# A change to a kernel

A Trainium2 kernel in Tile for eight cores. Each change is traced through the code before it is run; then its result is given, and at the end why.

## The inputs

From the reference program:

~~~python
D_MODEL = 1024
BATCH = 1
SEQ = 2048
DEPTH = 1
CHUNK = 64
HEAD_DIM = 64
N_HEADS_SB = 4
N_HEADS_CH = 8
CONV_CH = 256
CONV_WIDTH = 3
N_PREV_CHUNKS = 8
BAND = (N_PREV_CHUNKS + 1) * CHUNK
REL_CLIP = 128
Q_BLOCK = 128
D_SB = N_HEADS_SB * HEAD_DIM
D_CH = N_HEADS_CH * HEAD_DIM
D_MIX = D_SB + D_CH + CONV_CH
D_IN = 3 * D_SB + 3 * D_CH + 3 * CONV_CH
N_OUT_GROUPS = D_MIX // HEAD_DIM
D_FF = ((8 * D_MODEL // 3 + 255) // 256) * 256
EPS = 1e-6
kernel_name = "hybrid_stickbreak_chunkattn_shortconv_block"
_drawn_inputs = setup_float32
def setup_float32(seed: int = 0) -> dict:
    key = jax.random.key(0)
    ks = jax.random.split(key, 14)
    f32 = jnp.float32
    def gain(k, n):
        return 1.0 + 0.02 * jax.random.normal(k, (DEPTH, n), f32)
    return {
        "x": jax.random.normal(ks[0], (BATCH, SEQ, D_MODEL), f32),
        "attn_norm_w": gain(ks[1], D_MODEL),
        "w_in": jax.random.normal(ks[2], (DEPTH, D_MODEL, D_IN), f32) * D_MODEL ** -0.5,
        "q_norm_w": gain(ks[3], HEAD_DIM),
        "k_norm_w": gain(ks[4], HEAD_DIM),
        "rel_bias": 0.1 * jax.random.normal(ks[5], (DEPTH, N_HEADS_CH, 2 * REL_CLIP + 1), f32),
        "conv_w": jax.random.normal(ks[6], (DEPTH, CONV_WIDTH, CONV_CH), f32) * CONV_WIDTH ** -0.5,
        "out_norm_w": gain(ks[7], D_MIX),
        "w_out": jax.random.normal(ks[8], (DEPTH, D_MIX, D_MODEL), f32) * D_MIX ** -0.5,
        "ffn_norm_w": gain(ks[9], D_MODEL),
        "w_gate": jax.random.normal(ks[10], (DEPTH, D_MODEL, D_FF), f32) * D_MODEL ** -0.5,
        "w_up": jax.random.normal(ks[11], (DEPTH, D_MODEL, D_FF), f32) * D_MODEL ** -0.5,
        "w_down": jax.random.normal(ks[12], (DEPTH, D_FF, D_MODEL), f32) * D_FF ** -0.5,
    }
def setup_float32(seed=0):
    import zlib
    import numpy as np
    out = dict(_drawn_inputs(seed))
    spreads = {}
    factors = {'q_norm_w': 4.525,
     'k_norm_w': 5.723,
     'out_norm_w': 3.726,
     'ffn_norm_w': 5.106,
     'rel_bias': 3.528}
    for name, (base, spread) in spreads.items():
        noise = np.random.default_rng([zlib.crc32(name.encode()), seed]).standard_normal(out[name].shape)
        drawn = base * np.exp(spread * noise) if base else spread * noise
        out[name] = __import__('jax').numpy.asarray(drawn.astype(out[name].dtype))
    for name, factor in factors.items():
        out[name] = (out[name] * factor).astype(out[name].dtype)
    return out
def setup_inputs():
    return {k: jnp.asarray(v).astype(jnp.bfloat16) for k, v in setup_float32(0).items()}
~~~

## The kernel

This version passes the check below. Parts that the changes do not touch are left out, as marked.

~~~python
from contextlib import ExitStack
import numpy as np
import concourse.bass as bass
import concourse.tile as tile
from concourse import mybir
BF = mybir.dt.bfloat16
FP = mybir.dt.float32
HF = mybir.dt.float16
AF = mybir.ActivationFunctionType
OP = mybir.AluOpType
AX = mybir.AxisListType
EPS = 1e-6
GROUPS = [list(range(8))]
NEG = -30000.0
def input_shard_spec():
    return {"rel_bias": (None, ("core_a", "core_b", "hbm"), None)}
def kernel(tc, ins, outs):
    nc = tc.nc
    out = outs[0]
    pid = nc.sync.partition_id()
    pidg = nc.gpsimd.partition_id()
    def dep(after, before):
        tc.add_manual_dep(
            after.ins, before.ins.name,
            mybir.DependencyInfo(mybir.DependencyClass.NoSync, mybir.DependencyReason.DATA),
            reason="order",
        )
    state = {"load": None, "phase": []}
    def act_phase(name):
        ld = nc.scalar.preload_act_table_set(name)
        for i in state["phase"]:
            dep(ld, i)
        state["load"] = ld
        state["phase"] = [ld]
    def act(*a, **k):
        i = nc.scalar.activation(*a, **k)
        dep(i, state["load"])
        state["phase"].append(i)
        return i
    with (
# ... lines 41 to 44 left out
        tc.tile_pool(name="dram", bufs=1, space=bass.MemoryType.DRAM) as dp,
        tc.psum_pool(name="ps", bufs=1) as pp,
        tc.manual_schedule(engines={mybir.EngineType.PE, mybir.EngineType.Activation, mybir.EngineType.DVE}),
    ):
        g = nc.gpsimd
        v = nc.vector
        mm = nc.tensor.matmul
        KQ, V0, VW = 384, 384, 132
        MSG = KQ + 2 * VW
        def et(name, dt=FP):
            return pp.tile([128, 512 if dt == FP else 1024], dt, name=name, tag="e", bufs=6)
        def wide(name):
            return pp.tile([128, 1024], FP, name=name, tag="o", bufs=1)
        def rows(a):
            return a.rearrange("(r p) -> r p", p=128)
        onw = ins["out_norm_w"]
        prm0 = cp.tile([8, 128], BF, name="prm0")
        prm = cp.tile([32, 128], BF, name="prm")
        prh = cp.tile([1, 128], BF, name="prh")
        rbrow = cp.tile([1, 384], BF, name="rbrow")
        rbt = cp.tile([1, 384], BF, name="rbt")
        ident = cp.tile([128, 128], BF, name="ident")
        identh = cp.tile([128, 128], HF, name="identh")
        zer = cp.tile([128, 512], BF, name="zer")
        v.memset(zer[:], 0.0)
        v.memset(prm[:], 0.0)
        v.memset(rbt[:], 0.0)
        nc.scalar.dma_start(out=prm0[:], in_=rows(ins["attn_norm_w"][0, :]))
        nc.scalar.dma_start(out=prm[8:16, :], in_=rows(ins["ffn_norm_w"][0, :]))
        nc.scalar.dma_start(out=prm[16:24, :], in_=rows(onw[0, :]))
        nc.scalar.dma_start(out=prm[24:30, :], in_=ins["conv_w"][0].rearrange("w (r p) -> (w r) p", p=128))
        act_phase("natural_log_exp_and_others")
        x = ins["x"]
        xr = ap.tile([128, 2, 1024], BF, name="xr")
        for t in range(2):
            nc.sync.dma_start(out=xr[:, t, :], in_=x[0, bass.ds(pid * 256 + t * 128, 128), :])
        table = np.zeros((8, 128, 8), np.float32)
        for c in range(8):
            table[c, :, 0] = 1.0 if c > 0 else 0.0
            table[c, :, 1] = float(c % 2)
            table[c, :, 2] = 1.0 - float(c % 2)
# ... lines 86 to 91 left out
        ct = cp.tile([128, 8], FP, name="ct")
        xh = kp.tile([128, 1024], BF, name="xh", tag="b2", bufs=4)
        g.memset(ident[:], 0.0)
        g.affine_select(out=ident[:], in_=ident[:], pattern=[[-1, 128]], compare_op=OP.not_equal, fill=1.0, base=0, channel_multiplier=1)
        v.tensor_copy(out=identh[:], in_=ident[:])
        g.dma_start(out=ct[:], in_=tab[bass.ds(pidg, 1), :, :].rearrange("c p n -> (c p) n"))
        g.dma_start(out=rbrow[0:1, 0:257], in_=ins["rel_bias"][0, 0:1, :])
        g.dma_start(out=xh[0:2, :], in_=x[0, bass.ds((pidg * 256 + 2046) % 2048, 2), :])
        g.dma_start(out=prm[30:31, 0:64], in_=ins["q_norm_w"][0:1, :])
        g.dma_start(out=prm[30:31, 64:128], in_=ins["k_norm_w"][0:1, :])
        w_in = ins["w_in"][0].rearrange("(k p) n -> p k n", p=128)
        wi = {}
        def w8(shape, name):
            return wp.tile(shape, BF, name=name, tag="w8", bufs=9)
        def ldw(*parts):
            t = w8([128, 8, 512], "wi")
            o = 0
            for a, n in parts:
                nc.sync.dma_start(out=t[:, :, o:o + n], in_=w_in[:, :, a:a + n])
                for q in range(0, n, 64):
                    wi[a + q] = (t, o + q)
                o += n
        def wcol(k, c0, n):
            t, o = wi[c0]
            return t[:, k, o:o + n]
# ... lines 117 to 124 left out
        anti = cp.tile([128, 128], BF, name="anti")
        blk = cp.tile([128, 128], BF, name="blk")
        wm65 = cp.tile([65, 128], BF, name="wm65")
        negT = cp.tile([128, 128], HF, name="negT")
        dmask = kp.tile([128, 128], FP, name="dmask", tag="b2", bufs=4)
        farm = cp.tile([128, 64], BF, name="farm")
        fark = cp.tile([128, 64], BF, name="fark")
        cw = cp.tile([128, 144], HF, name="cw")
        H = cp.tile([128, 256], BF, name="H")
        def sel(t, base, pat, cm, cmp, fill):
            g.affine_select(out=t[:], in_=t[:], pattern=pat, compare_op=cmp, fill=fill, base=base, channel_multiplier=cm)
# ... lines 136 to 141 left out
        srcA = ap.tile([128, 8, MSG], HF, name="srcA", tag="t8a", bufs=1)
        recvA = ap.tile([128, 8, MSG], HF, name="recvA", tag="t11", bufs=1)
        qa = ap.tile([128, 2048], HF, name="qa")
        ka = ap.tile([128, 2048], HF, name="ka")
        mp = ap.tile([128, 16, 65], BF, name="mp")
        mx = cp.tile([128, 16], FP, name="mx")
        mxd = cp.tile([128, 16], FP, name="mxd")
# ... lines 149 to 163 left out
        for t in range(2):
            v.memset(srcA[:, :, V0 + t * VW + 64:V0 + t * VW + 65], 1.0)
            v.memset(srcA[:, :, V0 + t * VW + 129:V0 + t * VW + 132], 0.0)
        g.memset(qa[64:128, :], 0.0)
        g.memset(ka[64:128, :], 0.0)
        g.memset(ka[64:65, :], 1.0)
        cols = cp.tile([128, 40], FP, name="cols")
        nw = cp.tile([128, 8], FP, name="nw")
        pw = et("pw")
        def warm(n, cnt=512):
            for _ in range(n):
                mm(pw[:, 0:cnt], lhsT=zer[:, 0:128], rhs=zer[:, 0:cnt], start=True, stop=True)
        warm(12)
        pt = et("pt", BF)
        nc.tensor.transpose(pt[:, 0:8], prm0[:, :], ident[0:8, 0:8])
        v.tensor_copy(out=nw[:], in_=pt[:, 0:8])
        xT = ap.tile([128, 8, 258], HF, name="xT", tag="t4a", bufs=1)
        def rms_rows(src, n, d, tag):
            junk = kp.tile([128, 1024], BF, name="junk", tag="b2", bufs=4)
            st = kp.tile([128, 4], FP, name="st" + tag, bufs=4)
            act(junk[0:n, 0:d], src, AF.Square, accum_out=st[0:n, 0:1])
            act(st[0:n, 1:2], st[0:n, 0:1], AF.Ln, bias=EPS, scale=1.0 / d)
            act(st[0:n, 2:3], st[0:n, 1:2], AF.Exp, scale=-0.5)
            return st[0:n, 2:3]
        def bcol(c0, n, m):
            return cols[:, c0:c0 + n].unsqueeze(2).to_broadcast([128, n, m])
        xss = []
        for t in range(2):
            r = rms_rows(xr[:, t, :], 128, 1024, "x")
            xs = kp.tile([128, 1024], HF, name="xs", tag="b2", bufs=4)
            v.tensor_scalar(out=xs[:], in0=xr[:, t, :], scalar1=r, scalar2=None, op0=OP.mult)
            xss.append(xs)
        for t in range(2):
            px = et("px", HF)
            for k in range(8):
                nc.tensor.transpose(px[:, k * 128:(k + 1) * 128], xss[t][:, k * 128:(k + 1) * 128], identh[:])
            warm(3)
            nk = 8 if t == 0 else 4
            v.tensor_tensor(out=xT[:, 0:nk, t * 128:(t + 1) * 128], in0=px[:, 0:nk * 128].rearrange("p (k n) -> p k n", k=nk),
                            in1=nw[:, 0:nk].unsqueeze(2).to_broadcast([128, nk, 128]), op=OP.mult)
            for k in range(nk, 8):
                act(xT[:, k, t * 128:(t + 1) * 128], px[:, k * 128:(k + 1) * 128], AF.Copy, scale=nw[:, k:k + 1])
        v.tensor_copy(out=srcA[64:128, :, 0:256].rearrange("p s (i c) -> p s i c", i=2),
                      in_=ct[64:128, 5:7].unsqueeze(1).unsqueeze(3).to_broadcast([64, 8, 2, 128]))
        rbc = cp.tile([1, 1], FP, name="rbc")
        v.tensor_copy(out=rbc[:], in_=rbrow[0:1, 256:257])
        v.tensor_scalar(out=rbt[0:1, 0:257], in0=rbrow[0:1, 0:257], scalar1=rbc[:, 0:1], scalar2=None, op0=OP.subtract)
        rbd = dp.tile([1, 384], BF, name="rbd")
        nc.sync.dma_start(out=rbd[:], in_=rbt[:])
        rbv = rbd[:]
        nc.sync.dma_start(out=H[:], in_=bass.AP(rbv.tensor, rbv.offset + 1, [[1, 128], [1, 256]]))
        def mm2(po_, lo, c0, c1):
            for k in range(8):
                for half_, cc_ in ((0, c0), (1, c1)):
                    mm(po_[half_ * 64:half_ * 64 + 64, lo:lo + 256], lhsT=wcol(k, cc_, 64), rhs=xT[:, k, 0:256], start=(k == 0), stop=(k == 7))
        def mm1(po_, lo, c0):
            for k in range(8):
                mm(po_[:, lo:lo + 256], lhsT=wcol(k, c0, 128), rhs=xT[:, k, 0:256], start=(k == 0), stop=(k == 7))
# ... lines 222 to 231 left out
        for e in range(2):
            dst = sA5[:, :, e, :, 256:384]
            src = pq[e * 64:e * 64 + 64].rearrange("p (i u c) -> p i u c", i=2, u=2)
            if e == 0:
                v.tensor_scalar(out=dst, in0=src, scalar1=0.125, scalar2=None, op0=OP.mult)
            else:
                act(dst, src, AF.Copy, scale=0.125)
        def exchange(recv, src, acquire=None):
            with tc.collective(replica_groups=GROUPS, shared_outs=[recv], sems=1) as cc:
                inc = cc.remote_dma_broadcast_einops(recv, src, remote_sem=cc.sems[0], rearrange="R p S c -> S p R c")
                cc.wait_inc(cc.sems[0], inc, acquire=[recv])
        exchange(recvA[:, :, 0:KQ], srcA[:, :, 0:KQ])
        ptc = et("ptc", BF)
        nc.tensor.transpose(ptc[:, 0:32], prm[:, :], ident[0:32, 0:32])
        v.tensor_copy(out=cols[:, 0:32], in_=ptc[:, 0:32])
        wqk = cp.tile([128, 1], FP, name="wqk")
        v.tensor_scalar(out=wqk[0:64, :], in0=cols[0:64, 30:31], scalar1=0.125, scalar2=None, op0=OP.mult)
        v.tensor_copy(out=wqk[64:128, :], in_=cols[64:128, 30:31])
        srcB = ap.tile([128, 8, 256], HF, name="srcB", tag="t4b", bufs=1)
        recvB = ap.tile([128, 8, 256], HF, name="recvB")
        pend = []
        def qk_norm():
            pb_, sq_, p_ = pend.pop(0)
            pm = et("pm")
            mm(pm[:], lhsT=blk[:], rhs=sq_[:], start=True, stop=True)
            rs = kp.tile([128, 512], FP, name="rs", tag="rs", bufs=2)
            act(rs[:], pm[:], AF.Ln, bias=EPS)
            act(rs[:], rs[:], AF.Exp, scale=-0.5)
            v.scalar_tensor_tensor(out=srcB[:, p_ * 2:p_ * 2 + 2, :].rearrange("p s c -> p (s c)"), in0=pb_[:],
                                   scalar=wqk[:, 0:1], in1=rs[:], op0=OP.mult, op1=OP.mult)
        for piece in range(4):
            pb = et("pb")
            for s in range(2):
                S = piece * 2 + s
                mm2(pb, s * 256, 768 + 64 * S, 1280 + 64 * S)
            sq = kp.tile([128, 512], BF, name="sq", tag="P", bufs=5)
# ... lines 268 to 271 left out
            if piece == 0:
                rh = rms_rows(xh[0:2, :], 2, 1024, "h")
                xhs = kp.tile([2, 1024], HF, name="xhs", tag="b2", bufs=4)
# ... lines 275 to 277 left out
        for t in range(2):
# ... lines 279 to 282 left out
            if t == 0:
# ... lines 284 to 286 left out
                Me = cp.tile([128, 128], HF, name="Me")
                Mo = cp.tile([128, 128], HF, name="Mo")
                Ne = cp.tile([128, 128], BF, name="Ne")
                No = cp.tile([128, 128], BF, name="No")
                v.tensor_scalar(out=Me[:], in0=dmask[:], scalar1=ct[:, 2:3], scalar2=ct[:, 1:2], op0=OP.mult, op1=OP.add)
                v.tensor_scalar(out=Mo[:], in0=dmask[:], scalar1=ct[:, 1:2], scalar2=None, op0=OP.mult)
                v.tensor_scalar(out=Ne[:], in0=Me[:], scalar1=1.0, scalar2=-NEG, op0=OP.subtract, op1=OP.mult)
                v.tensor_scalar(out=No[:], in0=Mo[:], scalar1=1.0, scalar2=-NEG, op0=OP.subtract, op1=OP.mult)
                MM, NM = (Me, Mo), (Ne, No)
            v.tensor_copy(out=vt[t][:, :, 0:64], in_=pc_[:].rearrange("p (s d) -> p s d", s=8))
        sbs = ExitStack()
        sbp = sbs.enter_context(tc.sbuf_pool(name="sb", bufs=1))
        pC = wide("pC")
        for b in range(2):
            mm(pC[:, b * 512:(b + 1) * 512], lhsT=zer[:, 0:128], rhs=zer[:], start=True, stop=False)
        def kA(kb):
            return recvA[:, kb // 2, (kb % 2) * 128:(kb % 2) * 128 + 128]
        def qA(lo_j, hi_j):
            return recvA[:, lo_j:hi_j, 256:384]
        sp = {}
        cpend = []
        def carry():
            kb, lo_j, hi_j = cpend.pop(0)
            mm(pC[:, lo_j * 128:hi_j * 128], lhsT=cw[:, 16 - kb:144 - kb], rhs=sp[kb][:, (lo_j - kb // 2) * 128:(hi_j - kb // 2) * 128],
               start=False, stop=(kb == 0))
        def sb1(kb, lo_j, hi_j):
            j0 = kb // 2
            n = (hi_j - lo_j) * 128
            pz = et("pz")
            mm(pz[:, 0:n], lhsT=kA(kb), rhs=qA(lo_j, hi_j), start=True, stop=True)
            if kb not in sp:
                sp[kb] = sbp.tile([128, (8 - j0) * 128], HF, name=f"sp{kb}")
            o = (lo_j - j0) * 128
            act(sp[kb][:, o:o + n], pz[:, 0:n], AF.Softplus)
            if lo_j == j0:
                v.tensor_tensor(out=sp[kb][:, 0:128], in0=sp[kb][:, 0:128], in1=MM[kb % 2][:], op=OP.mult)
            cpend.append((kb, lo_j, hi_j))
            if len(cpend) > 2:
                carry()
        pieces = []
        for kb in range(15, -1, -1):
            j0 = kb // 2
            if j0 < 4:
                pieces += [(kb, 4, 8), (kb, j0, 4)]
            else:
                pieces += [(kb, j0, 8)]
        def sbn(n):
            for _ in range(n):
                if pieces:
                    sb1(*pieces.pop(0))
        sbn(2)
        pvs = et("pvs")
        for t in range(2):
            for k in range(8):
                mm(pvs[:, t * 256:(t + 1) * 256], lhsT=xT[:, k, t * 128:(t + 1) * 128], rhs=wcol(k, 512, 256), start=(k == 0), stop=(k == 7))
            v.tensor_copy(out=vt[t][:, :, 65:129].rearrange("p (h u) d -> p h u d", u=2),
                          in_=pvs[:, t * 256:(t + 1) * 256].rearrange("p (h d) -> p h d", h=4).unsqueeze(2).to_broadcast([128, 4, 2, 64]))
            sbn(2)
        exchange(recvA[:, :, V0:MSG], srcA[:, :, V0:MSG])
        ph = et("ph", HF)
        for k in range(8):
            nc.tensor.transpose(ph[:, 2 * k:2 * k + 2], xhs[:, k * 128:(k + 1) * 128], identh[0:2, 0:2])
        pth = et("pth", BF)
        nc.tensor.transpose(pth[:, 0:1], prh[:, :], ident[0:1, 0:1])
        v.tensor_tensor(out=xT[:, :, 256:258], in0=ph[:, 0:16].rearrange("p (k n) -> p k n", k=8),
                        in1=nw[:].unsqueeze(2).to_broadcast([128, 8, 2]), op=OP.mult)
        v.tensor_copy(out=cols[:, 31:32], in_=pth[:, 0:1])
        v.tensor_tensor(out=cols[0:64, 32:33], in0=cols[0:64, 31:32], in1=ct[0:64, 2:3], op=OP.mult)
        v.tensor_tensor(out=cols[0:64, 33:34], in0=cols[0:64, 31:32], in1=ct[0:64, 1:2], op=OP.mult)
        v.tensor_tensor(out=cols[64:128, 34:35], in0=cols[64:128, 31:32], in1=ct[64:128, 4:5], op=OP.mult)
        v.tensor_tensor(out=cols[64:128, 35:36], in0=cols[64:128, 31:32], in1=ct[64:128, 3:4], op=OP.mult)
        yc = ap.tile([128, 2, 256], BF, name="yc")
        sqc = kp.tile([128, 512], BF, name="sqc", tag="sqc", bufs=1)
        ycf = kp.tile([128, 512], FP, name="ycf", tag="ycf", bufs=1)
        hcs = {}
        def conv1(c):
# ... lines 363 to 366 left out
            gc = kp.tile([128, 258], FP, name="gc", tag="b2", bufs=4)
            act(gc[:], pg[:, 0:258], AF.Copy)
            hc = kp.tile([128, 258], FP, name="hc", tag="hc", bufs=1)
            v.tensor_tensor(out=hc[:, 2:258], in0=px_[:, 0:256], in1=gc[:, 0:256], op=OP.mult)
            v.scalar_tensor_tensor(out=hc[:, 0:2], in0=px_[:, 256:258], scalar=ct[:, 0:1], in1=gc[:, 256:258], op0=OP.mult, op1=OP.mult)
            cv = kp.tile([128, 256], FP, name="cv", tag="cv", bufs=1)
# ... lines 373 to 376 left out
        def conv2(c):
            pgb = et("pgb")
            for k in range(8):
                mm(pgb[:, 0:256], lhsT=wcol(k, 2304 + c * 128, 128), rhs=xT[:, k, 0:256], start=(k == 0), stop=(k == 7))
            v.tensor_tensor(out=ycf[:, c * 256:(c + 1) * 256], in0=pgb[:, 0:256], in1=hcs[c][:], op=OP.mult)
            act(sqc[:, c * 256:(c + 1) * 256], ycf[:, c * 256:(c + 1) * 256], AF.Square)
        mrow = []
        dg = {}
        def rowneg():
            q0 = mrow.pop(0)
            pr = et("pr")
            for i in range(4):
                mm(pr[0:65, i * 128:(i + 1) * 128], lhsT=mp[:, q0 + i, :], rhs=ident[:], start=True, stop=True)
            act(qa[64:65, q0 * 128:q0 * 128 + 512], pr[64:65, :], AF.Copy)
        def ch1(t):
            if t % 4 == 0:
                dg["d"] = et("pD")
            pD = dg["d"]
            d0 = (t % 4) * 128
            lo = max(0, t - 4)
            off = 4 - (t - lo)
            qt = qa[:, t * 128:(t + 1) * 128]
            if t > 0:
                pS = et("pS")
                mm(pS[:, off * 128:512], lhsT=qt, rhs=ka[:, lo * 128:t * 128], start=True, stop=False)
                if t >= 4:
                    mm(pS[:, 0:64], lhsT=ident[:], rhs=farm[:], start=False, stop=False)
                mm(pS[:, 384:512], lhsT=H[:, 128:256], rhs=anti[:], start=False, stop=True)
            mm(pD[:, d0:d0 + 128], lhsT=qt, rhs=ka[:, t * 128:(t + 1) * 128], start=True, stop=False)
            mm(pD[:, d0:d0 + 128], lhsT=H[:, 0:128], rhs=anti[:], start=False, stop=True)
            if t > 0:
                v.tensor_reduce(out=mx[:, t:t + 1], in_=pS[:, off * 128:512], axis=AX.X, op=OP.max, negate=True)
            if t % 4 == 3:
                q0 = t - 3
                v.tensor_reduce(out=mxd[:, q0:q0 + 4], in_=pD[:].rearrange("p (i c) -> p i c", i=4), axis=AX.X, op=OP.max, negate=True)
                v.tensor_tensor(out=mp[:, q0:q0 + 4, 64:65], in0=mx[:, q0:q0 + 4].unsqueeze(2), in1=mxd[:, q0:q0 + 4].unsqueeze(2), op=OP.min)
                mrow.append(q0)
            elif t % 4 == 1 and mrow:
                rowneg()
# ... lines 416 to 429 left out
        wo = wp.tile([128, 8, 1024], BF, name="wo")
# ... lines 431 to 434 left out
        fw = []
        for f2 in range(11):
# ... lines 437 to 440 left out
            nc.sync.dma_start(out=t[:, :, 1, :], in_=wuv[:, :, f2 * 256:(f2 + 1) * 256])
            fw.append(t)
        wdv = ins["w_down"][0].rearrange("(k p) n -> p k n", p=128)
        wd = []
        for a in range(0, 22, 4):
            n = min(4, 22 - a)
            t = w8([128, 4, 1024], "wd")
            nc.sync.dma_start(out=t[:, 0:n, :], in_=wdv[:, a:a + n, :])
            wd.append(t)
        def split(b):
            cb = slice(b * 512, (b + 1) * 512)
            js = slice(b * 4, b * 4 + 4)
            tmp = kp.tile([128, 512], HF, name="ctmp", tag="P", bufs=5)
            act(recvA[64:80, js, 256:384], pC[64:80, cb].rearrange("p (j c) -> p j c", j=4), AF.Copy)
            act(tmp[96:112, :], pC[96:112, cb], AF.Copy)
            v.tensor_tensor(out=recvA[96:112, js, 256:384], in0=pC[96:112, cb].rearrange("p (j c) -> p j c", j=4),
                            in1=tmp[96:112, :].rearrange("p (j c) -> p j c", j=4), op=OP.subtract)
        srcC = ap.tile([128, 8, 256], BF, name="srcC", tag="t4a", bufs=1)
        recvC = ap.tile([128, 8, 256], BF, name="recvC")
        recvS = ap.tile([128, 8, 128], BF, name="recvS")
        srcS = ap.tile([128, 8, 128], BF, name="srcS")
        po = {}
        so = {}
        def chunk_item(gi, n_, kb, last):
            q0 = gi * 4
# ... lines 466 to 468 left out
            def front():
# ... lines 470 to 481 left out
                P = kp.tile([128, 512], HF, name="P", tag="P", bufs=5)
                act(P[:, 0:n], pT[:, 0:n], AF.Exp)
                return P
            def back(P):
                if n_ == 0:
                    po[gi] = et("po")
                mm(po[gi][0:65, c0:c0 + n], lhsT=recvA[:, kb // 2, V0 + (kb % 2) * VW:V0 + (kb % 2) * VW + 65], rhs=P[:, 0:n], start=(n_ == 0), stop=last)
                if last:
                    sqo = kp.tile([65, 512], BF, name="sqo", tag="sqo", bufs=2)
                    act(sqo[:], po[gi][0:65, :], AF.Square)
                    later.append([2, lambda: chunk_norm(gi, sqo)])
            return front, back
        def chunk_norm(gi, sqo):
            pmo = et("pmo")
            mm(pmo[:], lhsT=wm65[:], rhs=sqo[:], start=True, stop=True)
            rso = kp.tile([128, 512], FP, name="rso", tag="rs", bufs=2)
            act(rso[0:64, :], pmo[0:64, :], AF.Ln)
            act(rso[0:64, :], rso[0:64, :], AF.Exp, scale=-0.5)
            for e in range(2):
                v.scalar_tensor_tensor(out=srcC[e * 64:e * 64 + 64, gi * 2:gi * 2 + 2, :].rearrange("p s c -> p (s c)"), in0=po[gi][0:64, :],
                                       scalar=cols[0:64, 32 + e:33 + e], in1=rso[0:64, :], op0=OP.mult, op1=OP.mult)
            if gi == 3:
                exchange(recvC[:], srcC[:])
        def sb_item(kb, lo_j, hi_j):
            ob = lo_j * 128
            j0 = kb // 2
            ja = max(j0, lo_j)
            n = (hi_j - ja) * 128
            def front():
                pE = et("pE")
                mm(pE[:, 0:n], lhsT=kA(kb), rhs=qA(ja, hi_j), start=True, stop=False)
                if ja == j0:
                    mm(pE[:, 0:128], lhsT=ident[:], rhs=NM[kb % 2][:], start=False, stop=False)
                mm(pE[:, 0:n], lhsT=negT[:], rhs=sp[kb][:, (ja - j0) * 128:(hi_j - j0) * 128], start=False, stop=True)
                W = kp.tile([128, 512], HF, name="W", tag="P", bufs=5)
                act(W[:, 0:n], pE[:, 0:n], AF.Exp)
                return W
            def back(W):
                if "o" not in so:
                    so["o"] = wide("oS")
                oS = so["o"]
                if kb == 2 * hi_j - 1:
                    mm(oS[:, ob:ob + 512], lhsT=zer[:, 0:128], rhs=zer[:], start=True, stop=False)
                vb = V0 + (kb % 2) * VW + 1
                mm(oS[:, ja * 128:hi_j * 128], lhsT=recvA[:, kb // 2, vb:vb + 128], rhs=W[:, 0:n], start=False, stop=(kb == 0))
                if kb == 0:
                    b = lo_j // 4
                    cb = slice(b * 512, (b + 1) * 512)
                    sqs = kp.tile([128, 512], BF, name="sqs", tag="sqo", bufs=2)
                    act(sqs[:], oS[:, cb], AF.Square)
                    later.append([2, lambda: sb_norm(b, cb, sqs)])
            return front, back
        def sb_norm(b, cb, sqs):
            pms = et("pms")
            mm(pms[:], lhsT=blk[:], rhs=sqs[:], start=True, stop=True)
            rss = kp.tile([128, 512], FP, name="rss", tag="rs", bufs=2)
            act(rss[64:128, :], pms[64:128, :], AF.Ln, bias=EPS)
            act(rss[64:128, :], rss[64:128, :], AF.Exp, scale=-0.5)
            for e in range(2):
                v.scalar_tensor_tensor(out=srcS[e * 64:e * 64 + 64, b * 4:b * 4 + 4].rearrange("p s c -> p (s c)"), in0=so["o"][64:128, cb],
                                       scalar=cols[64:128, 34 + e:35 + e], in1=rss[64:128, :], op0=OP.mult, op1=OP.mult)
        def conv_norm():
            pmc = et("pmc")
            mm(pmc[:], lhsT=blk[:], rhs=sqc[:], start=True, stop=True)
            rsc = kp.tile([128, 512], FP, name="rsc", tag="rs", bufs=2)
            act(rsc[:], pmc[:], AF.Ln, bias=EPS)
            act(rsc[:], rsc[:], AF.Exp, scale=-0.5)
            for c in range(2):
                v.scalar_tensor_tensor(out=yc[:, c, :], in0=ycf[:, c * 256:(c + 1) * 256], scalar=cols[:, 22 + c:23 + c],
                                       in1=rsc[:, c * 256:(c + 1) * 256], op0=OP.mult, op1=OP.mult)
# ... lines 552 to 557 left out
        for kb in range(15, -1, -1):
            s1.append(sb_item(kb, 4, 8))
        for kb in range(7, -1, -1):
# ... lines 561 to 565 left out
        later = [[1, lambda: ch1(11)], [2, lambda: ch1(12)], [3, lambda: split(1)], [4, lambda: ch1(13)], [5, lambda: split(0)],
                 [6, lambda: ch1(14)], [7, lambda: ch1(15)], [9, rowneg], [11, conv_norm]]
        live = []
        while mrow:
            rowneg()
        def step():
            for l in later:
                l[0] -= 1
            while later and later[0][0] <= 0:
                later.pop(0)[1]()
# ... lines 576 to 583 left out
        yC = ap.tile([128, 4, 256], BF, name="yC")
        rC = recvC[:].rearrange("p (i e) c -> p i e c", e=2)
        v.tensor_tensor(out=yC[:], in0=rC[:, :, 0, :], in1=rC[:, :, 1, :], op=OP.add)
        py = {}
        for t in range(2):
# ... lines 589 to 594 left out
            for i, (l, w) in enumerate(passes):
                for b in range(2):
                    mm(py[t, b][:], lhsT=l, rhs=w[:, b * 512:(b + 1) * 512], start=(i == 0), stop=False)
                if t == 0 and i == 2:
                    while later:
                        later.pop(0)[1]()
        exchange(recvS[:], srcS[:])
        yS = ap.tile([128, 2, 256], BF, name="yS")
        rS = recvS[:].rearrange("p (i e t) c -> p i e t c", i=2, e=2)
        v.tensor_tensor(out=yS[:].rearrange("p i (t c) -> p i t c", t=2), in0=rS[:, :, 0, :, :], in1=rS[:, :, 1, :, :], op=OP.add)
        sbs.close()
        ffs = ExitStack()
        fp = ffs.enter_context(tc.sbuf_pool(name="ffn", bufs=2, reuse_waits="tile"))
        x1 = ap.tile([128, 2, 1024], FP, name="x1", tag="t8a", bufs=1)
        hT = ap.tile([128, 8, 256], BF, name="hT", tag="t4b", bufs=1)
        hss = []
        for t in range(2):
            tok = slice(t * 128, (t + 1) * 128)
            st = kp.tile([128, 4], FP, name="stf", bufs=2)
            for b in range(2):
                for i in range(2):
                    mm(py[t, b][:], lhsT=yS[:, i, tok], rhs=wo[:, i, b * 512:(b + 1) * 512], start=False, stop=(i == 1))
                junk = kp.tile([128, 512], BF, name="junkf", tag="P", bufs=5)
                act(junk[:], py[t, b][:], AF.Square, accum_out=st[:, b:b + 1])
            v.tensor_tensor(out=st[:, 2:3], in0=st[:, 0:1], in1=st[:, 1:2], op=OP.add)
            act(st[:, 2:3], st[:, 2:3], AF.Ln, bias=EPS, scale=1.0 / 1024)
            act(st[:, 3:4], st[:, 2:3], AF.Exp, scale=-0.5)
            hs = kp.tile([128, 1024], BF, name="hs", tag="b2", bufs=4)
            v.tensor_scalar(out=hs[:, 0:512], in0=py[t, 0][:], scalar1=st[:, 3:4], scalar2=None, op0=OP.mult)
            act(hs[:, 512:1024], py[t, 1][:], AF.Copy, scale=st[:, 3:4])
            hss.append(hs)
        pw = wide("pw2")
        warm(4)
        for t in range(2):
            hs = hss[t]
            for b in range(2):
                phx = et("phx", BF)
                for k in range(4):
                    nc.tensor.transpose(phx[:, k * 128:(k + 1) * 128], hs[:, b * 512 + k * 128:b * 512 + (k + 1) * 128], ident[:])
                v.tensor_tensor(out=hT[:, b * 4:b * 4 + 4, t * 128:(t + 1) * 128], in0=phx[:, 0:512].rearrange("p (k n) -> p k n", k=4),
                                in1=bcol(8 + b * 4, 4, 128), op=OP.mult)
            warm(4)
        for t in range(2):
            for b in range(2):
                v.tensor_copy(out=x1[:, t, b * 512:(b + 1) * 512], in_=py[t, b][:])
        act_phase("silu_and_others")
        aT = ap.tile([128, 22, 256], BF, name="aT", tag="t11", bufs=1)
        for f in range(22):
            pf = et("pf")
            for j in range(2):
                for k in range(8):
                    mm(pf[:, j * 256:(j + 1) * 256], lhsT=fw[f // 2][:, k, j, (f % 2) * 128:(f % 2) * 128 + 128], rhs=hT[:, k, :], start=(k == 0), stop=(k == 7))
            sg = kp.tile([128, 256], FP, name="sg", tag="rs", bufs=2)
            act(sg[:], pf[:, 0:256], AF.Silu)
            v.tensor_tensor(out=aT[:, f, :], in0=pf[:, 256:512], in1=sg[:], op=OP.mult)
        ov = out[0].rearrange("(r t p) n -> t p r n", r=8, t=2)
        for t in range(2):
            for b in range(2):
                pd = et("pd")
                for f in range(22):
                    mm(pd[:], lhsT=aT[:, f, t * 128:(t + 1) * 128], rhs=wd[f // 4][:, f % 4, b * 512:(b + 1) * 512], start=(f == 0), stop=(f == 21))
                yo = kp.tile([128, 512], BF, name="yo", tag="P", bufs=5)
                v.tensor_tensor(out=yo[:], in0=pd[:], in1=x1[:, t, b * 512:(b + 1) * 512], op=OP.add)
                ev = fp.tile([128, 8, 512], BF, name="ev", bufs=2)
                with tc.collective(replica_groups=GROUPS, shared_outs=[ev[:]], sems=1) as cc:
# ... lines 660 to 664 left out
~~~

## The check

Each version is built for the chip and then run in the instruction-level simulator with its race detector on. The run must end, and the outputs must be finite and agree with the reference within bounds. A version can fail by a data race, a semaphore race, a deadlock, NaN or inf, wrong values, a read of memory that it has not written, or a refusal by the build. The simulator fills memory that was never written with NaN and refuses most reads of bytes that still belong to an earlier tile. Tile gives a tile its slot at its first write; tiles of one tag take their slots in the order in which the code first writes them, while other ready work may be reordered; a deadlock over slots is found when the kernel is built. The race detector takes semaphore waits and drains, with what follows from them, as order. Queue order serves between TensorE's matmuls and transposes, except in the row-tile case below; on another engine it does not order a compute instruction's write after an earlier compute instruction's read, whatever the distance. It also counts as data races, when nothing orders them, two engines on one PSUM bank and 32-partition quadrant, reads included; two matmuls from different row tiles of one tiling mode into one bank and quadrant; and two Pool instructions in which different Q7 cores both read or both write the same 16 partitions, the cores being counted from each operand's start partition. A wait on an engine's compute instruction covers its earlier compute instructions. Most reads of SBUF or PSUM bytes last written under another tensor's name are refused, padding included.

## Change 1, to the kernel above

~~~diff
--- before.py
+++ after.py
@@ -53,12 +53,12 @@
         MSG = KQ + 2 * VW
         def et(name, dt=FP):
             return pp.tile([128, 512 if dt == FP else 1024], dt, name=name, tag="e", bufs=6)
-        def wide(name):
-            return pp.tile([128, 1024], FP, name=name, tag="o", bufs=1)
+        def ot(name):
+            return pp.tile([128, 512], FP, name=name, tag="o", bufs=2)
         def rows(a):
             return a.rearrange("(r p) -> r p", p=128)
         onw = ins["out_norm_w"]
-        prm0 = cp.tile([8, 128], BF, name="prm0")
+        prm0 = cp.tile([9, 128], BF, name="prm0")
         prm = cp.tile([32, 128], BF, name="prm")
         prh = cp.tile([1, 128], BF, name="prh")
         rbrow = cp.tile([1, 384], BF, name="rbrow")
@@ -69,10 +69,9 @@
         v.memset(zer[:], 0.0)
         v.memset(prm[:], 0.0)
         v.memset(rbt[:], 0.0)
-        nc.scalar.dma_start(out=prm0[:], in_=rows(ins["attn_norm_w"][0, :]))
-        nc.scalar.dma_start(out=prm[8:16, :], in_=rows(ins["ffn_norm_w"][0, :]))
-        nc.scalar.dma_start(out=prm[16:24, :], in_=rows(onw[0, :]))
-        nc.scalar.dma_start(out=prm[24:30, :], in_=ins["conv_w"][0].rearrange("w (r p) -> (w r) p", p=128))
+        nc.scalar.dma_start(out=prm0[0:8, :], in_=rows(ins["attn_norm_w"][0, :]))
+        nc.scalar.dma_start(out=prm0[8:9, 0:64], in_=ins["q_norm_w"][0:1, :])
+        nc.scalar.dma_start(out=prm0[8:9, 64:128], in_=ins["k_norm_w"][0:1, :])
         act_phase("natural_log_exp_and_others")
         x = ins["x"]
         xr = ap.tile([128, 2, 1024], BF, name="xr")
@@ -97,8 +96,9 @@
         g.dma_start(out=ct[:], in_=tab[bass.ds(pidg, 1), :, :].rearrange("c p n -> (c p) n"))
         g.dma_start(out=rbrow[0:1, 0:257], in_=ins["rel_bias"][0, 0:1, :])
         g.dma_start(out=xh[0:2, :], in_=x[0, bass.ds((pidg * 256 + 2046) % 2048, 2), :])
-        g.dma_start(out=prm[30:31, 0:64], in_=ins["q_norm_w"][0:1, :])
-        g.dma_start(out=prm[30:31, 64:128], in_=ins["k_norm_w"][0:1, :])
+        g.dma_start(out=prm[8:16, :], in_=rows(ins["ffn_norm_w"][0, :]))
+        g.dma_start(out=prm[16:24, :], in_=rows(onw[0, :]))
+        g.dma_start(out=prm[24:30, :], in_=ins["conv_w"][0].rearrange("w (r p) -> (w r) p", p=128))
         w_in = ins["w_in"][0].rearrange("(k p) n -> p k n", p=128)
         wi = {}
         def w8(shape, name):
@@ -168,15 +168,15 @@
         g.memset(ka[64:128, :], 0.0)
         g.memset(ka[64:65, :], 1.0)
         cols = cp.tile([128, 40], FP, name="cols")
-        nw = cp.tile([128, 8], FP, name="nw")
+        nw = cp.tile([128, 9], FP, name="nw")
         pw = et("pw")
         def warm(n, cnt=512):
             for _ in range(n):
                 mm(pw[:, 0:cnt], lhsT=zer[:, 0:128], rhs=zer[:, 0:cnt], start=True, stop=True)
         warm(12)
         pt = et("pt", BF)
-        nc.tensor.transpose(pt[:, 0:8], prm0[:, :], ident[0:8, 0:8])
-        v.tensor_copy(out=nw[:], in_=pt[:, 0:8])
+        nc.tensor.transpose(pt[:, 0:9], prm0[:, :], ident[0:9, 0:9])
+        v.tensor_copy(out=nw[:], in_=pt[:, 0:9])
         xT = ap.tile([128, 8, 258], HF, name="xT", tag="t4a", bufs=1)
         def rms_rows(src, n, d, tag):
             junk = kp.tile([128, 1024], BF, name="junk", tag="b2", bufs=4)
@@ -198,7 +198,7 @@
             for k in range(8):
                 nc.tensor.transpose(px[:, k * 128:(k + 1) * 128], xss[t][:, k * 128:(k + 1) * 128], identh[:])
             warm(3)
-            nk = 8 if t == 0 else 4
+            nk = 4
             v.tensor_tensor(out=xT[:, 0:nk, t * 128:(t + 1) * 128], in0=px[:, 0:nk * 128].rearrange("p (k n) -> p k n", k=nk),
                             in1=nw[:, 0:nk].unsqueeze(2).to_broadcast([128, nk, 128]), op=OP.mult)
             for k in range(nk, 8):
@@ -241,12 +241,9 @@
                 inc = cc.remote_dma_broadcast_einops(recv, src, remote_sem=cc.sems[0], rearrange="R p S c -> S p R c")
                 cc.wait_inc(cc.sems[0], inc, acquire=[recv])
         exchange(recvA[:, :, 0:KQ], srcA[:, :, 0:KQ])
-        ptc = et("ptc", BF)
-        nc.tensor.transpose(ptc[:, 0:32], prm[:, :], ident[0:32, 0:32])
-        v.tensor_copy(out=cols[:, 0:32], in_=ptc[:, 0:32])
         wqk = cp.tile([128, 1], FP, name="wqk")
-        v.tensor_scalar(out=wqk[0:64, :], in0=cols[0:64, 30:31], scalar1=0.125, scalar2=None, op0=OP.mult)
-        v.tensor_copy(out=wqk[64:128, :], in_=cols[64:128, 30:31])
+        v.tensor_scalar(out=wqk[0:64, :], in0=nw[0:64, 8:9], scalar1=0.125, scalar2=None, op0=OP.mult)
+        v.tensor_copy(out=wqk[64:128, :], in_=nw[64:128, 8:9])
         srcB = ap.tile([128, 8, 256], HF, name="srcB", tag="t4b", bufs=1)
         recvB = ap.tile([128, 8, 256], HF, name="recvB")
         pend = []
@@ -296,9 +293,9 @@
             v.tensor_copy(out=vt[t][:, :, 0:64], in_=pc_[:].rearrange("p (s d) -> p s d", s=8))
         sbs = ExitStack()
         sbp = sbs.enter_context(tc.sbuf_pool(name="sb", bufs=1))
-        pC = wide("pC")
+        pC = [ot("pC") for b in range(2)]
         for b in range(2):
-            mm(pC[:, b * 512:(b + 1) * 512], lhsT=zer[:, 0:128], rhs=zer[:], start=True, stop=False)
+            mm(pC[b][:], lhsT=zer[:, 0:128], rhs=zer[:], start=True, stop=False)
         def kA(kb):
             return recvA[:, kb // 2, (kb % 2) * 128:(kb % 2) * 128 + 128]
         def qA(lo_j, hi_j):
@@ -307,7 +304,8 @@
         cpend = []
         def carry():
             kb, lo_j, hi_j = cpend.pop(0)
-            mm(pC[:, lo_j * 128:hi_j * 128], lhsT=cw[:, 16 - kb:144 - kb], rhs=sp[kb][:, (lo_j - kb // 2) * 128:(hi_j - kb // 2) * 128],
+            b = lo_j // 4
+            mm(pC[b][:, (lo_j - 4 * b) * 128:(hi_j - 4 * b) * 128], lhsT=cw[:, 16 - kb:144 - kb], rhs=sp[kb][:, (lo_j - kb // 2) * 128:(hi_j - kb // 2) * 128],
                start=False, stop=(kb == 0))
         def sb1(kb, lo_j, hi_j):
             j0 = kb // 2
@@ -319,9 +317,9 @@
             o = (lo_j - j0) * 128
             act(sp[kb][:, o:o + n], pz[:, 0:n], AF.Softplus)
             if lo_j == j0:
-                v.tensor_tensor(out=sp[kb][:, 0:128], in0=sp[kb][:, 0:128], in1=MM[kb % 2][:], op=OP.mult)
+                g.tensor_tensor(out=sp[kb][:, 0:128], in0=sp[kb][:, 0:128], in1=MM[kb % 2][:], op=OP.mult)
             cpend.append((kb, lo_j, hi_j))
-            if len(cpend) > 2:
+            if len(cpend) > 4:
                 carry()
         pieces = []
         for kb in range(15, -1, -1):
@@ -335,12 +333,12 @@
                 if pieces:
                     sb1(*pieces.pop(0))
         sbn(2)
-        pvs = et("pvs")
-        for t in range(2):
+        for t in range(2):
+            pvs = et("pvs")
             for k in range(8):
-                mm(pvs[:, t * 256:(t + 1) * 256], lhsT=xT[:, k, t * 128:(t + 1) * 128], rhs=wcol(k, 512, 256), start=(k == 0), stop=(k == 7))
+                mm(pvs[:, 0:256], lhsT=xT[:, k, t * 128:(t + 1) * 128], rhs=wcol(k, 512, 256), start=(k == 0), stop=(k == 7))
             v.tensor_copy(out=vt[t][:, :, 65:129].rearrange("p (h u) d -> p h u d", u=2),
-                          in_=pvs[:, t * 256:(t + 1) * 256].rearrange("p (h d) -> p h d", h=4).unsqueeze(2).to_broadcast([128, 4, 2, 64]))
+                          in_=pvs[:, 0:256].rearrange("p (h d) -> p h d", h=4).unsqueeze(2).to_broadcast([128, 4, 2, 64]))
             sbn(2)
         exchange(recvA[:, :, V0:MSG], srcA[:, :, V0:MSG])
         ph = et("ph", HF)
@@ -348,8 +346,11 @@
             nc.tensor.transpose(ph[:, 2 * k:2 * k + 2], xhs[:, k * 128:(k + 1) * 128], identh[0:2, 0:2])
         pth = et("pth", BF)
         nc.tensor.transpose(pth[:, 0:1], prh[:, :], ident[0:1, 0:1])
+        ptc = et("ptc", BF)
+        nc.tensor.transpose(ptc[:, 0:32], prm[:, :], ident[0:32, 0:32])
+        v.tensor_copy(out=cols[:, 0:31], in_=ptc[:, 0:31])
         v.tensor_tensor(out=xT[:, :, 256:258], in0=ph[:, 0:16].rearrange("p (k n) -> p k n", k=8),
-                        in1=nw[:].unsqueeze(2).to_broadcast([128, 8, 2]), op=OP.mult)
+                        in1=nw[:, 0:8].unsqueeze(2).to_broadcast([128, 8, 2]), op=OP.mult)
         v.tensor_copy(out=cols[:, 31:32], in_=pth[:, 0:1])
         v.tensor_tensor(out=cols[0:64, 32:33], in0=cols[0:64, 31:32], in1=ct[0:64, 2:3], op=OP.mult)
         v.tensor_tensor(out=cols[0:64, 33:34], in0=cols[0:64, 31:32], in1=ct[0:64, 1:2], op=OP.mult)
@@ -387,7 +388,7 @@
             pr = et("pr")
             for i in range(4):
                 mm(pr[0:65, i * 128:(i + 1) * 128], lhsT=mp[:, q0 + i, :], rhs=ident[:], start=True, stop=True)
-            act(qa[64:65, q0 * 128:q0 * 128 + 512], pr[64:65, :], AF.Copy)
+            v.tensor_copy(out=qa[64:65, q0 * 128:q0 * 128 + 512], in_=pr[64:65, :])
         def ch1(t):
             if t % 4 == 0:
                 dg["d"] = et("pD")
@@ -448,12 +449,11 @@
             nc.sync.dma_start(out=t[:, 0:n, :], in_=wdv[:, a:a + n, :])
             wd.append(t)
         def split(b):
-            cb = slice(b * 512, (b + 1) * 512)
             js = slice(b * 4, b * 4 + 4)
             tmp = kp.tile([128, 512], HF, name="ctmp", tag="P", bufs=5)
-            act(recvA[64:80, js, 256:384], pC[64:80, cb].rearrange("p (j c) -> p j c", j=4), AF.Copy)
-            act(tmp[96:112, :], pC[96:112, cb], AF.Copy)
-            v.tensor_tensor(out=recvA[96:112, js, 256:384], in0=pC[96:112, cb].rearrange("p (j c) -> p j c", j=4),
+            act(tmp[96:112, :], pC[b][96:112, :], AF.Copy)
+            v.tensor_copy(out=recvA[64:80, js, 256:384], in_=pC[b][64:80, :].rearrange("p (j c) -> p j c", j=4))
+            v.tensor_tensor(out=recvA[96:112, js, 256:384], in0=pC[b][96:112, :].rearrange("p (j c) -> p j c", j=4),
                             in1=tmp[96:112, :].rearrange("p (j c) -> p j c", j=4), op=OP.subtract)
         srcC = ap.tile([128, 8, 256], BF, name="srcC", tag="t4a", bufs=1)
         recvC = ap.tile([128, 8, 256], BF, name="recvC")
@@ -503,7 +503,6 @@
             if gi == 3:
                 exchange(recvC[:], srcC[:])
         def sb_item(kb, lo_j, hi_j):
-            ob = lo_j * 128
             j0 = kb // 2
             ja = max(j0, lo_j)
             n = (hi_j - ja) * 128
@@ -517,28 +516,25 @@
                 act(W[:, 0:n], pE[:, 0:n], AF.Exp)
                 return W
             def back(W):
-                if "o" not in so:
-                    so["o"] = wide("oS")
-                oS = so["o"]
+                b = lo_j // 4
                 if kb == 2 * hi_j - 1:
-                    mm(oS[:, ob:ob + 512], lhsT=zer[:, 0:128], rhs=zer[:], start=True, stop=False)
+                    so[b] = ot("oS")
+                    mm(so[b][:], lhsT=zer[:, 0:128], rhs=zer[:], start=True, stop=False)
                 vb = V0 + (kb % 2) * VW + 1
-                mm(oS[:, ja * 128:hi_j * 128], lhsT=recvA[:, kb // 2, vb:vb + 128], rhs=W[:, 0:n], start=False, stop=(kb == 0))
+                mm(so[b][:, (ja - lo_j) * 128:(hi_j - lo_j) * 128], lhsT=recvA[:, kb // 2, vb:vb + 128], rhs=W[:, 0:n], start=False, stop=(kb == 0))
                 if kb == 0:
-                    b = lo_j // 4
-                    cb = slice(b * 512, (b + 1) * 512)
                     sqs = kp.tile([128, 512], BF, name="sqs", tag="sqo", bufs=2)
-                    act(sqs[:], oS[:, cb], AF.Square)
-                    later.append([2, lambda: sb_norm(b, cb, sqs)])
+                    act(sqs[:], so[b][:], AF.Square)
+                    later.append([2, lambda: sb_norm(b, sqs)])
             return front, back
-        def sb_norm(b, cb, sqs):
+        def sb_norm(b, sqs):
             pms = et("pms")
             mm(pms[:], lhsT=blk[:], rhs=sqs[:], start=True, stop=True)
             rss = kp.tile([128, 512], FP, name="rss", tag="rs", bufs=2)
             act(rss[64:128, :], pms[64:128, :], AF.Ln, bias=EPS)
             act(rss[64:128, :], rss[64:128, :], AF.Exp, scale=-0.5)
             for e in range(2):
-                v.scalar_tensor_tensor(out=srcS[e * 64:e * 64 + 64, b * 4:b * 4 + 4].rearrange("p s c -> p (s c)"), in0=so["o"][64:128, cb],
+                v.scalar_tensor_tensor(out=srcS[e * 64:e * 64 + 64, b * 4:b * 4 + 4].rearrange("p s c -> p (s c)"), in0=so[b][64:128, :],
                                        scalar=cols[64:128, 34 + e:35 + e], in1=rss[64:128, :], op0=OP.mult, op1=OP.mult)
         def conv_norm():
             pmc = et("pmc")
@@ -606,47 +602,74 @@
         ffs = ExitStack()
         fp = ffs.enter_context(tc.sbuf_pool(name="ffn", bufs=2, reuse_waits="tile"))
         x1 = ap.tile([128, 2, 1024], FP, name="x1", tag="t8a", bufs=1)
-        hT = ap.tile([128, 8, 256], BF, name="hT", tag="t4b", bufs=1)
-        hss = []
+        hT = ap.tile([128, 2, 8, 128], BF, name="hT", tag="t4b", bufs=1)
+        sts, hss = [], []
+        pw = ot("pw2")
+        def fnorm(t):
+            st = sts[t]
+            v.tensor_tensor(out=st[:, 2:3], in0=st[:, 0:1], in1=st[:, 1:2], op=OP.add)
+            act(st[:, 2:3], st[:, 2:3], AF.Ln, bias=EPS, scale=1.0 / 1024)
+            act(st[:, 3:4], st[:, 2:3], AF.Exp, scale=-0.5)
+            hs = kp.tile([128, 1024], BF, name="hs", tag="b2", bufs=4)
+            v.tensor_scalar(out=hs[:, 0:512], in0=py[t, 0][:], scalar1=st[:, 3:4], scalar2=None, op0=OP.mult)
+            if t == 0:
+                v.tensor_scalar(out=hs[:, 512:1024], in0=py[t, 1][:], scalar1=st[:, 3:4], scalar2=None, op0=OP.mult)
+            else:
+                act(hs[:, 512:1024], py[t, 1][:], AF.Copy, scale=st[:, 3:4])
+            hss.append(hs)
+        def ftrans(t):
+            for b in range(2):
+                phx = et("phx", BF)
+                for k in range(4):
+                    nc.tensor.transpose(phx[:, k * 128:(k + 1) * 128], hss[t][:, b * 512 + k * 128:b * 512 + (k + 1) * 128], ident[:])
+                v.tensor_tensor(out=hT[:, t, b * 4:b * 4 + 4, :], in0=phx[:, 0:512].rearrange("p (k n) -> p k n", k=4),
+                                in1=bcol(8 + b * 4, 4, 128), op=OP.mult)
         for t in range(2):
             tok = slice(t * 128, (t + 1) * 128)
             st = kp.tile([128, 4], FP, name="stf", bufs=2)
+            sts.append(st)
             for b in range(2):
                 for i in range(2):
                     mm(py[t, b][:], lhsT=yS[:, i, tok], rhs=wo[:, i, b * 512:(b + 1) * 512], start=False, stop=(i == 1))
                 junk = kp.tile([128, 512], BF, name="junkf", tag="P", bufs=5)
                 act(junk[:], py[t, b][:], AF.Square, accum_out=st[:, b:b + 1])
-            v.tensor_tensor(out=st[:, 2:3], in0=st[:, 0:1], in1=st[:, 1:2], op=OP.add)
-            act(st[:, 2:3], st[:, 2:3], AF.Ln, bias=EPS, scale=1.0 / 1024)
-            act(st[:, 3:4], st[:, 2:3], AF.Exp, scale=-0.5)
-            hs = kp.tile([128, 1024], BF, name="hs", tag="b2", bufs=4)
-            v.tensor_scalar(out=hs[:, 0:512], in0=py[t, 0][:], scalar1=st[:, 3:4], scalar2=None, op0=OP.mult)
-            act(hs[:, 512:1024], py[t, 1][:], AF.Copy, scale=st[:, 3:4])
-            hss.append(hs)
-        pw = wide("pw2")
-        warm(4)
-        for t in range(2):
-            hs = hss[t]
-            for b in range(2):
-                phx = et("phx", BF)
-                for k in range(4):
-                    nc.tensor.transpose(phx[:, k * 128:(k + 1) * 128], hs[:, b * 512 + k * 128:b * 512 + (k + 1) * 128], ident[:])
-                v.tensor_tensor(out=hT[:, b * 4:b * 4 + 4, t * 128:(t + 1) * 128], in0=phx[:, 0:512].rearrange("p (k n) -> p k n", k=4),
-                                in1=bcol(8 + b * 4, 4, 128), op=OP.mult)
-            warm(4)
+            if t == 0:
+                fnorm(0)
+        warm(5)
+        ftrans(0)
+        fnorm(1)
+        warm(2)
+        act_phase("silu_and_others")
+        aT = ap.tile([128, 22, 256], BF, name="aT", tag="t11", bufs=1)
+        pfs = {}
+        def gate_up(f, t=None):
+            if f not in pfs:
+                pfs[f] = et("pf")
+            pf = pfs[f]
+            for j in range(2):
+                for k in range(8):
+                    w = fw[f // 2][:, k, j, (f % 2) * 128:(f % 2) * 128 + 128]
+                    if t is None:
+                        mm(pf[:, j * 256:(j + 1) * 256], lhsT=w, rhs=hT[:, :, k, :], start=(k == 0), stop=(k == 7))
+                    else:
+                        mm(pf[:, j * 256 + t * 128:j * 256 + (t + 1) * 128], lhsT=w, rhs=hT[:, t, k, :], start=(k == 0), stop=(k == 7))
+        def swish(f):
+            sg = kp.tile([128, 256], FP, name="sg", tag="rs", bufs=2)
+            act(sg[:], pfs[f][:, 0:256], AF.Silu)
+            v.tensor_tensor(out=aT[:, f, :], in0=pfs[f][:, 256:512], in1=sg[:], op=OP.mult)
+        NS = 2
+        for f in range(NS):
+            gate_up(f, 0)
+        ftrans(1)
         for t in range(2):
             for b in range(2):
                 v.tensor_copy(out=x1[:, t, b * 512:(b + 1) * 512], in_=py[t, b][:])
-        act_phase("silu_and_others")
-        aT = ap.tile([128, 22, 256], BF, name="aT", tag="t11", bufs=1)
-        for f in range(22):
-            pf = et("pf")
-            for j in range(2):
-                for k in range(8):
-                    mm(pf[:, j * 256:(j + 1) * 256], lhsT=fw[f // 2][:, k, j, (f % 2) * 128:(f % 2) * 128 + 128], rhs=hT[:, k, :], start=(k == 0), stop=(k == 7))
-            sg = kp.tile([128, 256], FP, name="sg", tag="rs", bufs=2)
-            act(sg[:], pf[:, 0:256], AF.Silu)
-            v.tensor_tensor(out=aT[:, f, :], in0=pf[:, 256:512], in1=sg[:], op=OP.mult)
+        for f in range(NS):
+            gate_up(f, 1)
+            swish(f)
+        for f in range(NS, 22):
+            gate_up(f)
+            swish(f)
         ov = out[0].rearrange("(r t p) n -> t p r n", r=8, t=2)
         for t in range(2):
             for b in range(2):
~~~

### Trace

1. The hunks, in order.
 - `wide` (one two-bank tile, tag "o") becomes `ot` (one-bank tiles, tag "o", bufs=2).
 - `prm0` grows to 9 rows, with q/k norm weights in row 8. The `ffn_norm_w`, `out_norm_w` and `conv_w` loads into `prm` move to the gpsimd queue.
 - `nw` gets 9 columns, and the transpose uses `ident[0:9, 0:9]`.
 - `nk = 4` for both t.
 - `ptc` leaves the space after exchange A, and `wqk` reads `nw[:, 8:9]`.
 - `pC` becomes two tiles, and `carry` indexes `pC[b]`.
 - The mask multiply moves to `g`, and the carry lag goes from 2 to 4.
 - `pvs` is one tile per t.
 - `ptc` is transposed after `pth` and evacuated to `cols[:, 0:31]`; `xT` halo uses `nw[:, 0:8]`.
 - `rowneg` copies on DVE.
 - `split` uses `pC[b]`, with one copy on DVE.
 - `oS` becomes `so[b]`, one bank each.
 - The tail: `hT` becomes [128, 2, 8, 128], with `fnorm`, `ftrans`, `gate_up`, `swish` and NS = 2. The `x1` copies move behind `gate_up(f, 0)` and `ftrans(1)`.

2. PSUM space. Tag "e" is 6 tiles of 128 x 512 fp32, 2 KiB per partition, so 6 banks. Tag "o" is now 2 x 1 bank, formerly 1 x 2. The total is 8 banks, which the Trainium skill's PSUM page gives as all there are. It fits exactly.

3. Norm weights. Is `nw` column 8 complete? Row 8 takes q into columns 0:64 and k into 64:128. After the transpose these are partitions 0:64 and 64:128 of column 8. `wqk` halves read those partitions. `prm0` is fully covered by three DMAs, and the copy writes all 9 columns. Closed.

4. `prm` and `cols`. `v.memset(prm[:], 0.0)` fills all 32 rows; DMAs overwrite 8:30. Rows 0:8, 30 and 31 stay zero, so the transpose reads no unwritten byte. `cols[:, 0:31]` is written before `cols[:, 31:32]` from `pth`, and the products into 32:36 follow. The printed readers of `cols` (conv norm 22:24, `bcol(8...)`, 32:36) are later in the code. Closed by that order.

5. `nk = 4`. For t = 0 the ACT loop now covers k = 4..7 with `scale=nw[:, k:k+1]`, and DVE covers 0..3. All eight k are written. They read one `px` bank from two engines; Tile orders same-bank accesses between engines, as it already had to for t = 1.

6. `carry`. Pieces are (kb, 4, 8), (kb, j0, 4) or (kb, j0, 8) with j0 >= 4, so none crosses j = 4. First: kb = 15, j0 = 7, b = 1, columns 384:512. Middle: kb = 7, lo = 3, hi = 4, b = 0, columns 384:512. Last: kb = 0, 0..4, columns 0:512. Each bank was started by a zero matmul over all 512 columns, so each group accumulates. The lag of 4 only leaves more items to drain; the drain of `cpend` is not printed, so its form is not judged.

7. Pool multiply. `g.tensor_tensor` has `sp` and `MM`, both HF in SBUF, starting at partition 0, so GpSimd touches no PSUM. aside, each Q7 core handles its own 16 partitions in every such instruction. The cross-engine edges ACT → Pool → PE are Tile's. Closed.

8. `rowneg` and `split`. `v.tensor_copy` from PSUM `pr[64:65]` into HF SBUF is a legal read. In `split`, DVE reads `pC[b]` after ACT fills `tmp[96:112]`; one PSUM operand per instruction, and different engines on one bank are ordered by Tile.

9. Slots of tag "o". First writes run `pC[0]`, `pC[1]`, `so[1]` (kb = 15), `so[0]` (kb = 7), `pw2`. Does `so[1]` wait more than before? Formerly `oS` needed both splits finished, being the sole slot; now it needs at most one of them, so the requirement is weaker. `so[0]` needs the other slot. `pw2` needs a `so` tile done, whose last readers are the `sb_norm` calls, both run before the `recvS` exchange. Closed.

10. Tail, accumulation flags. `gate_up(0, 0)` writes columns 0:128 and 256:384; `gate_up(0, 1)` writes 128:256 and 384:512. Each group runs k = 0..7 to its end before the next `start=True`, which clears bits and not data. No partial sum is lost. `hT[:, :, k, :]` gives 2 x 128 = 256 columns in token order.

11. Tail, slots of tag "e". Where do the `py` tiles live? Their creation is left out (partly left out). Each `py[t, b][:]` receives 512 fp32 columns, a whole bank. All 8 banks belong to tags "e" and "o". Tag "o" cannot hold them: in the passing code `wide` had a single slot, and `warm(4)` wrote `pw2` there before the transposes, while `x1` copies behind those transposes still read all four `py`. A `py` in "o" would have made that a cycle. Therefore four `py` tiles hold four of the six "e" slots until the copies `v.tensor_copy(out=x1..., in_=py[t, b][:])`.

12. Run the remaining two "e" slots. `ftrans(0)` takes `phx` b = 0 and b = 1; both are freed by their DVE multiplies. `gate_up(0, 0)` first writes `pfs[0]` and `gate_up(1, 0)` first writes `pfs[1]`: occupied 4 + 2 = 6. Then `ftrans(1)` calls `et("phx", BF)` and its first transpose needs a seventh.

13. Which slot could come free?
 - `pfs[0]` is released after `swish(0)`, which follows `gate_up(0, 1)`. That matmul reads `hT[:, 1, k, :]`, written by `ftrans(1)`, the waiting work itself. `pfs[1]` is alike.
 - Any `py` tile is released after its `x1` copy. That copy is on DVE behind the `hT` multiplies of `ftrans(1)`, which read `phx`.

 PE waits for a DVE copy, and the DVE queue stands at a multiply that waits for PE.

14. Could the copies be moved ahead? They are ready once `py` is finished and `srcA`'s "t8a" slot is free. But `tc.manual_schedule(engines={PE, Activation, DVE})` names DVE and PE, so their order appears to be as written, and the Trainium skill's PSUM page gives the VectorE queue as strict FIFO. In the old text the copies stood before the first `pf`, with only `phx` using the two spare slots; the move removed that release. The cycle stands.

15. Remaining places. `pw = ot("pw2")` is rebound before `warm(5)`, with no `warm` call between. `fnorm(0)` reads `py[0, *]` while PE fills `py[1, *]` in other banks. `fnorm(1)` ACT work precedes `act_phase("silu_and_others")`. None fails.

16. Weighing. The only fault is slot exhaustion in tag "e": four `py`, two half-filled `pf`, then `phx`. It holds whatever the timing, and slot cycles are found at the build. The remaining doubt is whether the scheduler may hoist the `x1` copies on DVE. The forecast is a deadlock over slots.

Verdict before the run: it deadlocks (chance of passing: 5 in 100).

### Result

The version deadlocked.

~~~text
concourse.bass_interp.DeadlockException: Deadlock detected!
Tile fw_925 (needed by I-926, InstDMACopy from kernel.py::441) is waiting for a slot of tag 'w8' of pool 'wts' (bufs=9); all of that tag's slots are held by fw_889, fw_893, fw_897, fw_901, fw_905, fw_909, fw_913, fw_917, fw_921.
Tile phx_1543 (needed by I-1544, InstMatmult from kernel.py::624) is waiting for a slot of tag 'e' of pool 'ps' (bufs=6); all of that tag's slots are held by pf_1509, pf_1526, py_1406, py_1407, py_1429, py_1430.
If the tiles on a line above must be live at the same time, raise bufs= for their tag or give some of them another tag.
Core 0, ins I-929, InstDMACopy from kernel.py::441 deadlocked waiting for instruction I-926, InstDMACopy from kernel.py::441 to start in instruction I-929
Core 0, ins I-930, InstDMACopy from kernel.py::442 deadlocked waiting for instruction I-926, InstDMACopy from kernel.py::441 to start in instruction I-930
Core 0, ins I-932, InstDMACopy from kernel.py::449 deadlocked waiting for instruction I-929, InstDMACopy from kernel.py::441 to start in instruction I-932
Core 0, ins I-934, InstDMACopy from kernel.py::449 deadlocked waiting for instruction I-932, InstDMACopy from kernel.py::449 to start in instruction I-934
Core 0, ins I-936, InstDMACopy from kernel.py::449 deadlocked waiting for instruction I-934, InstDMACopy from kernel.py::449 to start in instruction I-936
Core 0, ins I-1545, InstMatmult from kernel.py::624 deadlocked waiting for instruction I-1544, InstMatmult from kernel.py::624 to start in instruction I-1545
Core 0, ins I-1546, InstMatmult from kernel.py::624 deadlocked waiting for instruction I-1544, InstMatmult from kernels/tile_
~~~

## Trying a fix

Steps 11 to 13 found it. The message's `phx_1543` is the first transpose of `ftrans(1)`; tag 'e' (bufs=6) is full with `py_1406`, `py_1407`, `py_1429`, `py_1430`, `pf_1509` and `pf_1526`. `fw_925` only waits behind it. The `py[0, b]` copies must precede `ftrans(1)`.

~~~diff
--- before.py
+++ after.py
@@ -661,6 +661,7 @@
         for f in range(NS):
             gate_up(f, 0)
-        ftrans(1)
-        for t in range(2):
+        for t in range(2):
+            if t == 1:
+                ftrans(1)
             for b in range(2):
                 v.tensor_copy(out=x1[:, t, b * 512:(b + 1) * 512], in_=py[t, b][:])
~~~

The two copies of `py[0, b]` need no `phx`, so DVE reaches them and frees two slots. With two `py` and two `pf` held, the two `phx` tiles bring tag "e" to exactly six. `gate_up(2)` then finds a slot once a `phx` multiply is done. No tile is added. What weighs against it is a race or a value error earlier in the change, which the build's deadlock kept from being run, above all around the left-out lines. Chance of passing: 85 in 100.

The patched version passed the check.

The patched version passed, so the slot cycle is gone and no second fault showed; it was not run on a chip. The patch cures the fault and gives up one part of the change: the `py[0, b]` copies no longer stand behind `ftrans(1)`. "must precede" is too strong: by the printed code both slots of tag "o" are free after `warm(2)`, so giving them to the two `phx` of `ftrans(1)`, or to the two early `pf`, would also break the cycle. That `fw_925` "only waits behind it" agrees with the pass.

## Why change 1 failed

A tile that finds no free slot of its tag waits until one is released, so at least one holder needs a last use that does not depend on the waiting tile; the rule comes from the check's description of slots and from the message. Before the change, both transposes and the `x1` copies stood before the first `pf`. The `phx` tiles then had the two spare slots to themselves, and the copies that release the four `py` waited for no `pf`.

On a chip. The build stops while the instructions are being ordered, so no program exists and nothing reaches a chip.

The trace in hindsight. The forecast of a deadlock over slots was right, and steps 11 to 14 decided it.

Step 11 inferred the tag of `py`, whose creation is left out, from the bank count and the passing code; the message confirms "e". Step 14 left open whether the scheduler might hoist the `x1` copies ("appears to be as written"); the deadlock shows that they did not go ahead. The trace did not foresee the wait on 'w8', a consequence of the stop: it is gone in the patched version, which leaves those lines alone. The drain of `cpend` rests on left-out lines; the patched version keeps that code and passed.

To carry over. When a change moves the first write of a tile ahead of the last uses of earlier tiles of the same tag, count every live tile of that tag at each first write, and check that some release does not depend on the tile that is waiting.
